# A change to a kernel

A Trainium2 kernel in Tile. Each change is traced through the code before it is run; then its result is given, and at the end why.

## The inputs

From the reference program:

~~~python
D_MODEL = 1024
BATCH = 1
SEQ = 1024
DEPTH = 1
DEC_BATCH = 8
DEC_SEQ = 1
PAST_LEN = 8192
PAGE_SIZE = 128
SSM_WIDTH = D_MODEL // 2
SSM_GROUP = 16
SSM_GROUPS = SSM_WIDTH // SSM_GROUP
SSM_STATE = 64
SGU_WIDTH = D_MODEL // 2
SGU_CHUNK = 128
SGU_HEADS = 4
SGU_HEAD_DIM = SGU_WIDTH // SGU_HEADS
D_FF = 4 * D_MODEL
PLE_DIM = 256
IN_COLS = SSM_WIDTH + 2 * SGU_WIDTH + 2 * D_MODEL
DN_ALPHA = float((2 * DEPTH) ** 0.25)
DN_BETA = float((8 * DEPTH) ** -0.25)
LN_EPS = 1e-5
kernel_name = "s5_gmlp_gated_hybrid_step"
_first_inputs = setup_inputs
_narrow_inputs = setup_inputs
~~~

The reference program's inputs, by name, type and shape:

~~~text
x_prompt: float32 [1, 1024, 1024]
x_sample: float32 [8, 1, 1024]
state_ssm_re: float32 [1, 8, 32, 64]
state_ssm_im: float32 [1, 8, 32, 64]
p_prompt: float32 [1, 1, 1024, 256]
p_sample: float32 [1, 8, 1, 256]
w_in: float32 [1, 1024, 3584]
b_in: float32 [1, 3584]
ssm_lambda_re: float32 [1, 32, 64]
ssm_lambda_im: float32 [1, 32, 64]
ssm_log_dt: float32 [1, 32]
ssm_b_re: float32 [1, 32, 64, 16]
ssm_b_im: float32 [1, 32, 64, 16]
ssm_c_re: float32 [1, 32, 16, 64]
ssm_c_im: float32 [1, 32, 16, 64]
ssm_d: float32 [1, 512]
w_glu: float32 [1, 512, 512]
b_glu: float32 [1, 512]
sgu_ln_g: float32 [1, 512]
sgu_ln_b: float32 [1, 512]
sgu_w: float32 [1, 4, 128, 128]
sgu_b: float32 [1, 4, 128]
w_branch_a: float32 [1, 512, 1024]
w_branch_b: float32 [1, 512, 1024]
w_out: float32 [1, 1024, 1024]
b_out: float32 [1, 1024]
ln1_g: float32 [1, 1024]
ln1_b: float32 [1, 1024]
w_up: float32 [1, 1024, 4096]
b_up: float32 [1, 4096]
w_down: float32 [1, 4096, 1024]
b_down: float32 [1, 1024]
w_ple: float32 [1, 256, 1024]
w_ple_gate: float32 [1, 1024, 1024]
b_ple_gate: float32 [1, 1024]
ln2_g: float32 [1, 1024]
ln2_b: float32 [1, 1024]
~~~

## The kernel

This version passes the check below. Parts that the changes do not touch are left out, as marked.

~~~python
from contextlib import ExitStack
import math
import numpy as np
import concourse.bass as bass
import concourse.tile as tile
from concourse import mybir
from concourse._compat import with_exitstack
F32 = mybir.dt.float32
F32R = mybir.dt.float32r
I32 = mybir.dt.int32
AF = mybir.ActivationFunctionType
ALU = mybir.AluOpType
PSUM = bass.MemoryType.PSUM
DRAM = bass.MemoryType.DRAM
D = 1024
SEQ = 1024
NS = 8
NTOK = SEQ + NS
NT = 3
TT = NTOK // NT
KD = D // 128
DFF = 4096
FB = DFF // 128
G = 32
ALPHA = float(2.0 ** 0.25)
# ... lines 26 to 31 stand in the diff
def _layout():
    n = 0
    for name, w in (
        ("b_ua", 4), ("b_ub", 4), ("b_v", 4), ("b_ga", 8), ("b_gb", 8), ("b_glu", 4), ("b_out", 8),
        ("ln1_g", 8), ("ln1_b", 8), ("b_up", FB), ("b_down", 8), ("b_pg", 8),
        ("ln2_g", 8), ("ln2_b", 8), ("lam_re", 16), ("lam_im", 16), ("log_dt", 16),
        ("ssm_d", 16), ("w00", 4), ("sb0", 4),
    ):
        _COLS[name] = (n, w)
        n += w
    return n
NVEC = _layout()
@with_exitstack
def hybrid_step_kernel(ctx: ExitStack, tc: tile.TileContext, i, o):
    nc = tc.nc
    V = nc.vector
    S = nc.scalar
# ... lines 49 to 60 stand in the diff
        return p.tile([128, NTOK] if shape is None else shape, dt, tag=tag, name=name or tag)
    def stt(eng, out, in0, sc, in1, op0, op1):
        eng.scalar_tensor_tensor(out=out, in0=in0, scalar=sc, in1=in1, op0=op0, op1=op1)
    def tt(eng, out, a, b, op):
        eng.tensor_tensor(out=out, in0=a, in1=b, op=op)
    def ts(eng, out, a, s1, s2, op0, op1):
        eng.tensor_scalar(out=out, in0=a, scalar1=s1, scalar2=s2, op0=op0, op1=op1)
    def ts1(eng, out, a, s1, op0):
        eng.tensor_scalar(out=out, in0=a, scalar1=s1, scalar2=None, op0=op0)
    vec = cpool.tile([128, NVEC], F32, tag="vec", name="vec")
    ident = cpool.tile([128, 128], F32, tag="ident", name="ident")
    ones = cpool.tile([128, 128], F32, tag="ones", name="ones")
    def col(name, j=0):
        n, _ = _COLS[name]
        return vec[:, n + j:n + j + 1]
    def cols(name):
        n, w = _COLS[name]
        return vec[:, n:n + w]
    def split(hi, lo, src, hi_eng="act"):
        if hi_eng == "act":
            S.activation(out=hi, in_=src, func=AF.Copy)
        else:
            V.tensor_copy(out=hi, in_=src)
        tt(V, lo, src, hi.bitcast(F32), ALU.subtract)
    def wsl(w, j):
        return (w[:, 0, j * 128:(j + 1) * 128], w[:, 1, j * 128:(j + 1) * 128])
    def mm3(out, ws, xs, t0, n, start=True, stop=True):
        last = len(ws) - 1
        for k in range(len(ws)):
            wh, wl = ws[k]
            xh, xl = xs[k]
            sl = slice(t0, t0 + n)
            T.matmul(out, wh, xh[:, sl], start=(start and k == 0), stop=False)
            T.matmul(out, wh, xl[:, sl], start=False, stop=False)
            T.matmul(out, wl, xh[:, sl], start=False, stop=(stop and k == last))
    def big():
        return psb.tile([128, 3, 512], F32, tag="big", name="big")
    def fv(ps):
        return ps[:, :, 0:TT]
    def f3(u):
        return u.rearrange("p (t n) -> p t n", t=NT)
    def mm_full(ws, xs, t0=0, n=NT):
        ps = big()
        last = len(ws) - 1
        for k in range(len(ws)):
            wh, wl = ws[k]
            ah, al = xs[k]
            for w_, x_, st_, sp_ in ((wh, ah, k == 0, False), (wh, al, False, False),
                                     (wl, ah, False, k == last)):
                for t in range(t0, t0 + n):
                    T.matmul(ps[:, t, 0:TT], w_, x_[:, t * TT:(t + 1) * TT], start=st_, stop=sp_)
        return ps
    class Stream:
        SPL, RAW = 3, 6
        def __init__(self):
            self.src, self.raw, self.tiles = [], {}, {}
            self.nd = self.ns = 0
        def dma(self, upto):
            while self.nd < len(self.src) and self.nd <= upto:
                raw = rawp.tile([128, 1024], F32, tag="raw", name="raw")
                nc.sync.dma_start(out=raw, in_=self.src[self.nd])
                self.raw[self.nd] = raw
                self.nd += 1
        def split(self, upto):
            while self.ns < len(self.src) and self.ns <= upto:
                self.dma(self.ns)
                w = hlp.tile([128, 2, 1024], F32R, tag="hl", name="hl")
                split(w[:, 0, :], w[:, 1, :], self.raw.pop(self.ns))
                self.tiles[self.ns] = w
                self.ns += 1
                self.dma(min(self.ns - 1 + 3, upto + 3))
        def get(self, idx):
            self.split(idx + self.SPL)
            return self.tiles.pop(idx)
    st = Stream()
    names = []
    def reg(name, ap):
        names.append(name)
        st.src.append(ap)
    for m in range(4):
        reg(("ua", m), i["w_ua"][m])
    for m in range(16):
        reg(("gate", m), i["w_gate"][m])
    for m in range(4):
        reg(("v", m), i["w_v"][m])
    for m in range(4):
        reg(("ub", m), i["w_ub"][m])
    for m in range(2):
        reg(("glu", m), i["w_glu"][m])
    for m in range(8):
        reg(("pab", m), i["w_pab"][m])
# ... lines 152 to 175 stand in the diff
    ud = [dram.tile([128, NTOK], F32, tag=f"ud{k}", name=f"ud{k}") for k in range(4)]
    yd = [dram.tile([128, NTOK], F32, tag=f"yd{k}", name=f"yd{k}") for k in range(4)]
    kp = [dram.tile([16, 8, 240], F32, tag=f"kp{k}", name=f"kp{k}") for k in range(4)]
    gd = [dram.tile([128, NTOK], F32, tag=f"gd{k}", name=f"gd{k}") for k in range(16)]
    xh = [unit(f"A{k}", F32R, name=f"xh{k}") for k in range(KD)]
    xl = [unit(f"A{8 + k}", F32R, name=f"xl{k}") for k in range(KD)]
    xs = list(zip(xh, xl))
    ssm_ctx = ExitStack()
    sp = ssm_ctx.enter_context(tc.tile_pool(name="ssm", bufs=1))
    sp2 = ssm_ctx.enter_context(tc.tile_pool(name="ssm2", bufs=2))
    xtags = ["O", "T", "M", "Y", "O", "T", "L", "Sst"]
    xn = [0]
    xraw = {}
    def dma_x(t, k0, n):
        tg = xtags[xn[0] % 8]
        raw = (sp2 if tg in "OT" else sp).tile([128, n, TT], F32, tag=tg, name="xraw")
        xn[0] += 1
        nc.sync.dma_start(out=raw, in_=i["xT"][k0:k0 + n, :, t * TT:(t + 1) * TT].rearrange("k p n -> p k n"))
        xraw[t, k0] = raw
    def split_x(t, k0, n):
        sl = slice(t * TT, (t + 1) * TT)
        for j in range(n):
            k = k0 + j
            split(xh[k][:, sl], xl[k][:, sl], xraw[t, k0][:, j, :], "act" if k % 2 else "dve")
    V.memset(ones, 1.0 / D)
    wps = pss.tile([128, 512], F32, tag="sm", name="wps")
    for _ in range(11):
        T.matmul(wps[:, 0:128], ones, ones, start=True, stop=True)
    w0 = rawp.tile([128, 1024], F32, tag="raw", name="raw")
    h0_ = hlp.tile([128, 2, 1024], F32R, tag="hl", name="hl")
    for k in range(2):
        c = slice(k * 512, (k + 1) * 512)
        dma_x(0, k, 1)
        nc.sync.dma_start(out=w0[:, c], in_=i["w_ua"][0][:, c])
    for k in range(2):
        c = slice(k * 512, (k + 1) * 512)
        V.tensor_copy(out=xh[k][:, 0:TT], in_=xraw[0, k][:, 0, :])
        S.activation(out=h0_[:, 0, c], in_=w0[:, c], func=AF.Copy)
        tt(V, xl[k][:, 0:TT], xraw[0, k][:, 0, :], xh[k][:, 0:TT].bitcast(F32), ALU.subtract)
        tt(V, h0_[:, 1, c], w0[:, c], h0_[:, 0, c].bitcast(F32), ALU.subtract)
    st.tiles[0] = h0_
# ... lines 217 to 232 left out
    def uw_sl(m, k):
        c0 = (k % 2) * 512 + m * 128
# ... lines 235 to 239 left out
    cur = [None, 3]
# ... lines 241 to 246 left out
        S.activation(out=ubuf[m][:, t * TT:(t + 1) * TT], in_=r, func=AF.Identity, bias=col("b_ua", m))
    def ua_kouter(t):
        sl = slice(t * TT, (t + 1) * TT)
        rr = [region(t, m) for m in range(4)]
        for k in range(KD):
            for m in range(4):
                wh, wl = uw_sl(m, k)
# ... lines 254 to 264 left out
    for m in range(4):
        r_ = region(1, m)
        mm3(r_, [uw_sl(m, k) for k in range(KD)], xs, TT, TT)
# ... lines 268 to 278 left out
    def sm(shape=(128, 16), dt=F32, tag=None):
        cnt[0] += 1
        return sp.tile(list(shape), dt, tag=tag or f"s{cnt[0]}", name=f"s{cnt[0]}")
# ... lines 282 to 302 left out
        V.tensor_copy(out=ki, in_=k)
# ... lines 304 to 357 left out
    V.reciprocal(out=den, in_=den)
# ... lines 359 to 398 left out
    V.tensor_copy(out=er[:, 1, :], in_=pwr[:, 8, :])
    V.tensor_copy(out=ei[:, 1, :], in_=pwi[:, 8, :])
# ... lines 401 to 408 left out
    def setup_dve(q):
# ... lines 410 to 412 left out
        for g2 in range(2):
            pr = slice(64 * g2, 64 * g2 + 64)
# ... lines 415 to 447 left out
        for ri, src in enumerate((car, nai)):
# ... lines 449 to 453 left out
        ps = pss.tile([128, 512], F32, tag="sm", name="kps")
# ... lines 455 to 460 left out
        S.activation(out=kz[:, :, 1:8, :], in_=psv[:, :, 1:8, :], func=AF.Copy)
# ... lines 462 to 468 left out
        Tt = sp2.tile([128, 8, 128], F32, tag="T", name="Tt")
# ... lines 470 to 476 left out
            ps = pss.tile([128, 512], F32, tag="sm", name="tps")
# ... lines 478 to 481 left out
    def load_u(q):
        U = sp2.tile([128, 8, UC], F32, tag="U", name="U")
        Uq[q] = U
        src = ud[q].rearrange("(g c) x -> c g x", g=8)
# ... lines 486 to 497 left out
    def ssm_S(q):
# ... lines 499 to 501 left out
        done = 0
        for n in (3, 3, 2):
            ps = pss.tile([128, 512], F32, tag="sm", name="sps")
# ... lines 505 to 539 left out
        V.tensor_copy(out=cr_[:, 0, :], in_=er[:, 8, :])
        V.tensor_copy(out=cr_[:, 1, :], in_=ei[:, 8, :])
# ... lines 542 to 552 left out
        V.tensor_copy(out=C[:, :, :, 1:17], in_=Lv[:, :, :, :, 7])
# ... lines 554 to 558 left out
        V.tensor_copy(out=outst[:, :, g8], in_=C[:, :, :, 16])
# ... lines 560 to 591 left out
    def ssm_y(q):
        Hst = stS[q // 2]
        Y = sp.tile([128, 8, HC], F32, tag="Y", name="Y")
        done = 0
        for n in (3, 3, 2):
            ps = pss.tile([128, 512], F32, tag="sm", name="yps")
# ... lines 598 to 605 left out
        dst = yd[q].rearrange("(g c) x -> c g x", g=8)
# ... lines 607 to 612 left out
    for mp in range(2):
# ... lines 614 to 622 left out
    def gate_tile(m, t):
        if t == 0:
            gps[m] = (W("gate", m), big())
        w, ps = gps[m]
        mm3(ps[:, t, 0:TT], [wsl(w, k) for k in range(KD)], xs, t * TT, TT)
        if t == NT - 1:
            sg = unit(f"T{m % 2}", name="sg")
            S.activation(out=f3(sg), in_=fv(ps), func=AF.Sigmoid,
                         bias=col("b_ga" if m < 8 else "b_gb", m % 8))
# ... lines 632 to 668 left out
    for slot in range(48):
# ... lines 670 to 674 left out
    pools["B"] = ctx.enter_context(tc.tile_pool(name="unitsB", bufs=1))
# ... lines 676 to 685 left out
    RS_K = -0.375 * C1 ** 5
    def rsqrt_(y, x, a, b):
        yi = y.bitcast(I32)
        V.tensor_scalar(out=yi, in0=x.bitcast(I32), scalar1=1, scalar2=None,
                        op0=ALU.logical_shift_right)
        ts(V, yi, yi, -1.0, 1595932665.0, ALU.mult, ALU.add)
        tt(V, a, y, y, ALU.mult)
        tt(V, b, a, x, ALU.mult)
        stt(V, y, b, -2.38924456, y, ALU.add, ALU.mult)
        tt(V, a, y, y, ALU.mult)
        tt(V, b, a, x, ALU.mult)
        stt(V, a, b, -RS_A, b, ALU.add, ALU.mult)
        stt(V, y, a, RS_B, y, ALU.add, ALU.mult)
# ... lines 699 to 708 left out
    def y_in(m):
        r_ = unit(f"T{m % 2}", name="yr")
        nc.sync.dma_start(out=r_, in_=yd[m])
        S.activation(out=yt[m][:, 0:SEQ].rearrange("p (n s j) -> p s n j", s=8, n=8),
                     in_=r_[:, 0:SEQ].rearrange("p (s n j) -> p s n j", s=8, n=8),
                     func=AF.Gelu_apprx_tanh)
        S.activation(out=yt[m][:, SEQ:NTOK], in_=r_[:, SEQ:NTOK], func=AF.Gelu_apprx_tanh)
# ... lines 716 to 718 left out
        ps = mm_full([wsl(w, k) for k in range(KD)], xs)
        u = unit(f"B{m}", name=f"vf{m}")
        S.activation(out=f3(u), in_=fv(ps), func=AF.Gelu_apprx_tanh, bias=col("b_v", m))
# ... lines 722 to 729 left out
        ps = pss.tile([128, 512], F32, tag="sm", name="vps")
# ... lines 731 to 733 left out
        S.activation(out=v, in_=ps[0:np_, :], func=AF.Copy)
        V.bn_stats(out=vst[0:np_, n, :], in_=v)
        V.bn_aggr(out=vmv[0:np_, n, :], in_=vst[0:np_, n, :])
# ... lines 737 to 755 left out
        ps = big()
# ... lines 757 to 773 left out
        ps = big()
# ... lines 775 to 793 left out
        S.activation(out=f3(ubt[m]), in_=fv(ps), func=AF.Gelu_apprx_tanh, bias=col("b_ub", m))
# ... lines 795 to 807 left out
    for m in range(4):
        if m % 2 == 0:
            w = W("glu", m // 2)
        ps = mm_full([wsl(w, 4 * (m % 2) + k) for k in range(4)], yhl)
        sg = unit(f"T{m % 2}", name="sg")
        S.activation(out=f3(sg), in_=fv(ps), func=AF.Sigmoid, bias=col("b_glu", m))
# ... lines 814 to 821 left out
    mg = []
# ... lines 823 to 843 left out
    def ln_steps(src, t0, n, total, tmpu, gname, bname, fin):
        sl = slice(t0, t0 + n)
        y = total[:, sl]
        a, b, x = (tmpu[:, k * TT:k * TT + n] for k in range(3))
        pm = pss.tile([128, 512], F32, tag="sm", name="mps")
        mean = pm[:, 0:n]
        T.matmul(mean, ones, total[:, sl], start=True, stop=True)
        for m in range(8):
            tt(V, src[m][:, sl], src[m][:, sl], mean, ALU.subtract)
            part, eng = ((y, P), (x, V))[m % 2]
            if m < 2:
                S.activation(out=part, in_=src[m][:, sl], func=AF.Square)
            else:
                sq = (a, b)[m % 2]
                S.activation(out=sq, in_=src[m][:, sl], func=AF.Square)
                tt(eng, part, part, sq, ALU.add)
            if m % 4 == 3:
                yield
        yield
        pv = pss.tile([128, 512], F32, tag="sm", name="vps")
        var = pv[:, 0:n]
        T.matmul(var, ones, y, start=True, stop=False)
        T.matmul(var, ones, x, start=False, stop=True)
        yield
        ts1(V, x, var, EPS, ALU.add)
        rsqrt_(y, x, a, b)
        yield
        for m in range(8):
            s_ = src[m][:, sl]
            stt(V, s_, s_, col(gname, m), y, ALU.mult, ALU.mult)
            S.activation(out=s_, in_=s_, func=AF.Identity, scale=RS_K, bias=col(bname, m))
            if fin is not None:
                fin(m, sl)
            if m % 4 == 3:
                yield
    def ln_last(src, t0, n, total, tmpu, gname, bname, fin, step_):
        sl = slice(t0, t0 + n)
        xs_ = [s_[:, sl] for s_ in src]
        a, b, x = (tmpu[:, k * TT:k * TT + n] for k in range(3))
        d2, dl = (tmpv[:, k * TT:k * TT + n] for k in range(2))
        y, ssq = total[:, sl], tmpv[:, 2 * TT:2 * TT + n]
        q4, q5, q6 = (tmpw[:, k * TT:k * TT + n] for k in range(3))
        if step_ < 7:
            if step_ == 4:
                pm = pss.tile([128, 512], F32, tag="sm", name="mps")
                T.matmul(pm[:, 0:n], ones5, y, start=True, stop=True)
                V.tensor_copy(out=dl, in_=pm[:, 0:n])
            for m in (range(5) if step_ == 4 else (step_,)):
                tt(V, xs_[m], xs_[m], dl, ALU.subtract)
                sq = (ssq, a, b, a, q4, q5, q6)[m]
                S.activation(out=sq, in_=xs_[m], func=AF.Square)
                if 0 < m < 4:
                    tt(P, ssq, ssq, sq, ALU.add)
                elif m > 4:
                    tt(V, q4, q4, sq, ALU.add)
            return
        pm = pss.tile([128, 512], F32, tag="sm", name="mps")
        pv = pss.tile([128, 512], F32, tag="sm", name="vps")
        tt(V, xs_[7], xs_[7], dl, ALU.subtract)
        S.activation(out=b, in_=xs_[7], func=AF.Square)
        for m in (5, 6):
            T.matmul(pm[:, 0:n], ones, xs_[m], start=(m == 5), stop=False)
        for k, sq in enumerate((ssq, q4)):
            T.matmul(pv[:, 0:n], ones, sq, start=(k == 0), stop=False)
        T.matmul(pm[:, 0:n], ones, xs_[7], start=False, stop=True)
        T.matmul(pv[:, 0:n], ones, b, start=False, stop=True)
        S.activation(out=d2, in_=pm[:, 0:n], func=AF.Square)
        S.activation(out=dl, in_=pm[:, 0:n], func=AF.Copy)
        stt(V, x, pv[:, 0:n], EPS, d2, ALU.add, ALU.subtract)
        for m in range(8):
            tt(P, xs_[m], xs_[m], dl, ALU.subtract)
        rsqrt_(y, x, a, b)
        for m in range(8):
            stt(V, xs_[m], xs_[m], col(gname, m), y, ALU.mult, ALU.mult)
            if m in (7,):
                ts(V, xs_[m], xs_[m], RS_K, col(bname, m), ALU.mult, ALU.add)
            else:
                S.activation(out=xs_[m], in_=xs_[m], func=AF.Identity, scale=RS_K, bias=col(bname, m))
            fin(m, sl)
    class Queue:
        def __init__(self):
            self.q = []
        def add(self, gen):
            self.q.append(gen)
        def pull(self, n=1):
            while n and self.q:
                try:
                    next(self.q[0])
                    n -= 1
                except StopIteration:
                    self.q.pop(0)
# ... lines 935 to 1109 stand in the diff
    def kslices(w, nm):
        k, n = w.shape
        return np.ascontiguousarray(
            w.reshape(k // 128, 128, n // 128, 128).transpose(2, 1, 0, 3)).reshape(n // 128, 128, k)
    def colv(v):
        return v.reshape(-1, 128).T
    d = {}
    def order(x):
        return x.reshape(8, 16, CH, -1).transpose(0, 2, 1, 3).reshape(SEQ, -1)
    xp = order(A["x_prompt"][0])
    X = np.concatenate([xp, A["x_sample"][:, 0, :]], axis=0)
    d["xT"] = np.ascontiguousarray(X.T).reshape(KD, 128, NTOK)
    pp = order(A["p_prompt"][0, 0])
    PP = np.concatenate([pp, A["p_sample"][0, :, 0, :]], axis=0)
    d["pT"] = np.ascontiguousarray(PP.T).reshape(2, 128, NTOK)
    w_in = A["w_in"][0]
    d["w_ua"] = w_in[:, 0:512].reshape(4, 2, 128, 512).transpose(0, 2, 1, 3).reshape(4, 128, 1024)
    d["w_ub"] = kslices(w_in[:, 512:1024], 4)
    d["w_v"] = kslices(w_in[:, 1024:1536], 4)
    d["w_gate"] = kslices(w_in[:, 1536:3584], 16)
    d["w_glu"] = kslices(A["w_glu"][0], 4).reshape(2, 2, 128, 512).transpose(0, 2, 1, 3).reshape(2, 128, 1024)
# ... lines 1131 to 1142 stand in the diff
    vec = np.zeros((128, NVEC), f)
    def put(name, v, rows=128):
        n, w = _COLS[name]
        vec[:rows, n:n + w] = v
    put("b_ua", colv(b_in[0:512]))
    put("b_ub", colv(b_in[512:1024]))
    put("b_v", colv(b_in[1024:1536]))
    put("b_ga", colv(b_in[1536:2560]))
    put("b_gb", colv(b_in[2560:3584]))
    put("b_glu", colv(A["b_glu"][0]))
    for n in ("b_out", "ln1_g", "ln1_b", "b_up", "b_down", "ln2_g", "ln2_b"):
        put(n, colv(A[n][0]))
    put("b_pg", colv(A["b_ple_gate"][0]))
    put("lam_re", sep(A["ssm_lambda_re"][0]))
    put("lam_im", sep(A["ssm_lambda_im"][0]))
    put("log_dt", sep(np.repeat(A["ssm_log_dt"][0][:, None], 64, axis=1)))
    put("ssm_d", A["ssm_d"][0].reshape(16, 2, 16).transpose(1, 2, 0).reshape(32, 16), 32)
    put("w00", A["sgu_w"][0][:, 0, 0][None, :])
    put("sb0", A["sgu_b"][0][:, 0][None, :])
    d["vec"] = vec
    def sepb(x):
        return x.reshape(16, 2, 64, 16).transpose(1, 2, 0, 3).reshape(128, 16, 16)
# ... lines 1165 to 1167 left out
    def seph(x):
        return x.reshape(NS, 16, 2, 64).transpose(2, 3, 1, 0).reshape(128, 16, NS)
# ... lines 1170 to 1172 left out
    perm = np.arange(128).reshape(16, 8).T.reshape(128)
    sb = A["sgu_b"][0][:, perm].reshape(512)
    bc = np.concatenate([A["sgu_ln_g"][0], A["sgu_ln_b"][0], sb])
    d["bcv"] = np.repeat(bc[None, :], 128, axis=0)
    wt = A["sgu_w"][0][:, perm][:, :, perm].transpose(2, 0, 1).reshape(128, 512)
    mask = np.tril(np.ones((128, 128), f))[perm][:, perm].T
    d["sgu_w"] = np.concatenate([wt, mask], axis=1)
    return {k: np.ascontiguousarray(v, dtype=f) for k, v in d.items()}
_OUTS = {"o_y": (KD, 128, NTOK), "o_state": (128, 2, 16), "o_sstate": (128, 2, 16, NS), "o_v": (NS, 512)}
# ... lines 1182 to 1201 left out
~~~

## The check

Each version is built for the chip and then run in the instruction-level simulator with its race detector on. The run must end, and the outputs must be finite and agree with the reference within bounds. A version can fail by a data race, a semaphore race, a deadlock, NaN or inf, wrong values, a read of memory that it has not written, or a refusal by the build. The simulator fills memory that was never written with NaN and refuses most reads of bytes that still belong to an earlier tile. Tile gives a tile its slot at its first write; tiles of one tag take their slots in the order in which the code first writes them, while other ready work may be reordered; a deadlock over slots is found when the kernel is built. The race detector takes semaphore waits and drains, with what follows from them, as order. Queue order serves between TensorE's matmuls and transposes, except in the row-tile case below; on another engine it does not order a compute instruction's write after an earlier compute instruction's read, whatever the distance. It also counts as data races, when nothing orders them, two engines on one PSUM bank and 32-partition quadrant, reads included; two matmuls from different row tiles of one tiling mode into one bank and quadrant; and two Pool instructions in which different Q7 cores both read or both write the same 16 partitions, the cores being counted from each operand's start partition. A wait on an engine's compute instruction covers its earlier compute instructions. Most reads of SBUF or PSUM bytes last written under another tensor's name are refused, padding included.

## Change 1, to the kernel above

~~~diff
--- before.py
+++ after.py
@@ -26,6 +26,8 @@
 EPS = 1e-5
 CH = 8
 NCH = SEQ // CH
+HF = NTOK // 2
+QT = HF // 2
 UC = NCH + 2 * NS
 HC = NCH + NS
 _COLS = {}
@@ -49,12 +51,13 @@
     P = nc.gpsimd
     T = nc.tensor
     cpool = ctx.enter_context(tc.tile_pool(name="const", bufs=1))
-    rawp = ctx.enter_context(tc.tile_pool(name="raw", bufs=3))
+    rawp = ctx.enter_context(tc.tile_pool(name="raw", bufs=4))
     hlp = ctx.enter_context(tc.tile_pool(name="hl", bufs=4))
     dram = ctx.enter_context(tc.tile_pool(name="dram", bufs=1, space=DRAM))
     ua_pool = ctx.enter_context(tc.tile_pool(name="unitsA", bufs=1))
     pss = ctx.enter_context(tc.tile_pool(name="pss", bufs=2, space=PSUM))
-    psb = ctx.enter_context(tc.tile_pool(name="psb", bufs=2, space=PSUM))
+    psb_ctx = ExitStack()
+    psb = psb_ctx.enter_context(tc.tile_pool(name="psb", bufs=2, space=PSUM))
     pools = {"A": ua_pool}
     def unit(tag, dt=F32, shape=None, name=None):
         p = pools["B"] if tag[0] == "B" else pools["A"]
@@ -152,24 +155,13 @@
     for p_ in range(2):
         for m in range(8):
             reg(("out", p_, m), i["w_out"][m])
-    for m in range(2):
-        reg(("ple", m), i["w_ple"][m])
-    for p_ in range(2):
-        for m in range(8):
-            reg(("pg", p_, m), i["w_pg"][m])
-    NG = FB // 4
-    for f in range(4):
-        reg(("up", f), i["w_up"][f])
-    for g in range(NG - 2):
-        reg(("up", 4 * g + 4), i["w_up"][4 * g + 4])
-        for mp in range(4):
-            reg(("down", g, mp), i["w_down"][g * 4 + mp])
-        for j in range(1, 4):
-            reg(("up", 4 * g + 4 + j), i["w_up"][4 * g + 4 + j])
-    for f in range(28, 32):
-        reg(("up", f), i["w_up"][f])
-    for m in range(4):
-        reg(("dl", m), i["w_dl"][m])
+    for m in range(8):
+        reg(("pg", 0, m), i["w_pg"][m])
+    PGO = (0, 4, 1, 5, 2, 6, 3, 7)
+    for j, m in enumerate(PGO):
+        if j % 4 == 0:
+            reg(("ple", j // 4), i["w_ple"][j // 4])
+        reg(("pg", 1, m), i["w_pg"][m])
     order = {n: k for k, n in enumerate(names)}
     def W(*name):
         return st.get(order[name])
@@ -935,175 +927,457 @@
         def drain(self):
             self.pull(1 << 30)
     lnq = Queue()
+    psb_ctx.close()
+    psq = ctx.enter_context(tc.tile_pool(name="psq", bufs=3, space=PSUM))
+    def region2():
+        return psq.tile([128, 2, 512], F32, tag="q", name="q")
+    def rv(ps):
+        return ps[:, :, 0:QT]
+    def h2(u):
+        return u.rearrange("p (j n) -> p j n", j=2)
+    def mm_half(ps, ws, xs_, start=True, stop=True):
+        last = len(ws) - 1
+        for k in range(len(ws)):
+            wh, wl = ws[k]
+            ah, al = xs_[k]
+            for w_, x_, st_, sp_ in ((wh, ah, start and k == 0, False), (wh, al, False, False),
+                                     (wl, ah, False, stop and k == last)):
+                for j in range(2):
+                    T.matmul(ps[:, j, 0:QT], w_, x_[:, j * QT:(j + 1) * QT], start=st_, stop=sp_,
+                             skip_group_check=True)
     pre = [unit(f"A{m}", name=f"pre{m}") for m in range(8)]
     ssum = unit("T0", name="ssum")
     tmpu = unit("T1", name="lnt")
     xtag = ["B12", "B17", "B18", "B19"]
     xrs = {}
     passes = [(p_, m) for p_ in range(2) for m in range(8)]
-    tiles = {0: (0, 1), 1: (1, 2)}
-    def mm_pass(ws, xs_, t0, n):
-        if n > 1:
-            return mm_full(ws, xs_, t0, n)[:, t0:t0 + n, 0:TT]
-        r_ = big()[:, 0, 0:TT]
-        mm3(r_, ws, xs_, t0 * TT, TT)
-        return r_.unsqueeze(1)
+    half = lambda p_: slice(p_ * HF, (p_ + 1) * HF)
+    quarter = lambda j: slice(j * QT, (j + 1) * QT)
     def load_xr(j):
         if j < len(passes):
             p_, m = passes[j]
-            t0, n = tiles[p_]
             xr = unit(xtag[j % 4], name="xr")
-            nc.sync.dma_start(out=xr[:, 0:n * TT], in_=i["xT"][m][:, t0 * TT:(t0 + n) * TT])
+            nc.sync.dma_start(out=xr[:, 0:HF], in_=i["xT"][m][:, half(p_)])
             xrs[j] = xr
+    b1tags = {(0, m): t_ for m, t_ in enumerate(
+        ["A12", "A13", "A14", "A15", "B8", "B9", "B10", "B11"])}
+    b1tags.update({(1, m): t_ for m, t_ in enumerate(
+        ["A8", "A9", "A10", "A11", "B0", "B1", "B2", "B3"])})
+    xb = {}
+    def x1_split(m, sl):
+        p_ = sl.start // HF
+        if (p_, m) not in xb:
+            xb[p_, m] = unit(b1tags[p_, m], F32R, [128, 2, HF], name=f"xb{p_}_{m}")
+        o_ = slice(sl.start - p_ * HF, sl.stop - p_ * HF)
+        u = xb[p_, m]
+        split(u[:, 0, o_], u[:, 1, o_], pre[m][:, sl], "act" if m % 2 else "dve")
+    def xops(tiles):
+        return [(u[:, 0, :], u[:, 1, :]) for u in tiles]
     load_xr(0)
     load_xr(1)
     for j, (p_, m) in enumerate(passes):
         w = W("out", p_, m)
         load_xr(j + 2)
-        t0, n = tiles[p_]
-        sl = slice(t0 * TT, (t0 + n) * TT)
-        xr = xrs.pop(j)[:, 0:n * TT]
+        sl = half(p_)
+        xr = xrs.pop(j)[:, 0:HF]
         S.activation(out=xr, in_=xr, func=AF.Identity, scale=ALPHA, bias=col("b_out", m))
-        ps = mm_pass([wsl(w, k) for k in range(KD)], mg, t0, n)
-        v3 = lambda u: u.rearrange("p (t n) -> p t n", n=TT)
-        tt(V, v3(pre[m][:, sl]), ps, v3(xr), ALU.add)
+        ps = region2()
+        mm_half(ps, [wsl(w, k) for k in range(KD)], [(a[:, sl], b[:, sl]) for a, b in mg])
+        tt(V, h2(pre[m][:, sl]), rv(ps), h2(xr), ALU.add)
         if m == 1:
             tt(P, ssum[:, sl], pre[0][:, sl], pre[1][:, sl], ALU.add)
         elif m > 1:
             tt(P if m < 7 else V, ssum[:, sl], ssum[:, sl], pre[m][:, sl], ALU.add)
         if p_ == 0 and m == 7:
-            lnq.add(ln_steps(pre, 0, TT, ssum, tmpu, "ln1_g", "ln1_b", None))
-            cur[1] = 3
+            for q in range(2):
+                lnq.add(ln_steps(pre, q * QT, QT, ssum, tmpu, "ln1_g", "ln1_b", x1_split))
         if p_ == 1:
-            lnq.pull(1)
+            lnq.pull(2)
+    lnq.drain()
+    for q in range(2, 4):
+        lnq.add(ln_steps(pre, q * QT, QT, ssum, tmpu, "ln1_g", "ln1_b", x1_split))
+    acctags = ["B4", "B5", "B6", "B7", "B13", "B14", "B15", "B16"]
     ph = []
     for k in range(2):
-        praw = unit(f"B{8 + k}", name=f"praw{k}")
+        praw = unit(acctags[6 + k], name=f"praw{k}")
         nc.sync.dma_start(out=praw, in_=i["pT"][k])
-        a, b = unit(f"A{12 + k}", F32R, name=f"ph{k}"), unit(f"A{14 + k}", F32R, name=f"pl{k}")
+        a, b = unit(xtag[2 * k], F32R, name=f"ph{k}"), unit(xtag[2 * k + 1], F32R, name=f"pl{k}")
         split(a, b, praw)
         ph.append((a, b))
-    x1tags = ["B0", "B1", "B2", "B3", "B4", "B5", "B6", "B7", "A8", "A9", "A10", "A11",
-              "B13", "B14", "B15", "B16"]
-    x1hl = [(unit(x1tags[2 * m], F32R, name=f"x1h{m}"), unit(x1tags[2 * m + 1], F32R, name=f"x1l{m}"))
-            for m in range(8)]
-    acctags = ["B10", "B11", "B8", "B9", "B12", "B17", "B18", "B19"]
     acc = [unit(acctags[m], name=f"acc{m}") for m in range(8)]
+    accd = [dram.tile([128, NTOK], F32, tag=f"accd{m}", name=f"accd{m}") for m in range(8)]
+    def pg(p_, m):
+        w = W("pg", p_, m)
+        ps = region2()
+        mm_half(ps, [wsl(w, k) for k in range(KD)], xops([xb[p_, k] for k in range(KD)]))
+        S.activation(out=h2(acc[m][:, half(p_)]), in_=rv(ps), func=AF.Sigmoid, bias=col("b_pg", m))
+    for m in range(8):
+        pg(0, m)
+        lnq.pull(3)
     lnq.drain()
-    def x1_split(m, sl):
-        split(x1hl[m][0][:, sl], x1hl[m][1][:, sl], pre[m][:, sl], "act" if m % 2 else "dve")
+    ttags = [["T0", "T1", "B4", "B13"], ["A0", "A4", "B5", "B14"], ["A1", "A5", "B6", "B15"],
+             ["A2", "A6", "B7", "B16"]]
+    acctags = ["B4", "B5", "B6", "B7", "B13", "B14", "B15", "B16"]
+    xq = {n: [None] * 4 for n in ("11", "21", "22", "T1", "T2", "T3", "T4")}
+    for k in range(4):
+        xq["11"][k], xq["21"][k], xq["22"][k] = xb[0, k], xb[0, k + 4], xb[1, k + 4]
+    def x1_comb(k):
+        b11, b12 = pre[k][:, half(0)], pre[k][:, half(1)]
+        b21, b22 = pre[k + 4][:, half(0)], pre[k + 4][:, half(1)]
+        tt(V, b11, b12, b11, ALU.subtract)
+        tt(V, b12, b22, b12, ALU.subtract)
+        tt(V, b22, b22, b11, ALU.subtract)
+        tt(V, b21, b21, b22, ALU.subtract)
+        for n, src, tg in zip(("T1", "T2", "T3", "T4"), (b11, b22, b12, b21), ttags[k]):
+            u = unit(tg, F32R, [128, 2, HF], name=f"x{n}_{k}")
+            split(u[:, 0, :], u[:, 1, :], src, "act" if n in ("T1", "T3") else "dve")
+            xq[n][k] = u
+    for j, m in enumerate(PGO):
+        if j % 4 == 0:
+            wp = W("ple", j // 4)
+        pg(1, m)
+        for p_ in range(2):
+            ps = region2()
+            mm_half(ps, [wsl(wp, 2 * (j % 4) + k) for k in range(2)],
+                    [(a[:, half(p_)], b[:, half(p_)]) for a, b in ph])
+            tt(V, h2(acc[m][:, half(p_)]), h2(acc[m][:, half(p_)]), rv(ps), ALU.mult)
+        stt(V, acc[m], pre[m], ALPHA, acc[m], ALU.mult, ALU.add)
+        nc.sync.dma_start(out=accd[m], in_=acc[m])
+        if j % 2:
+            x1_comb(m - 4)
+    PROD = {"P1": "11", "P2": "21", "P3": "22", "P4": "T4", "P5": "T1", "P6": "T2", "P7": "T3"}
+    hd = [dram.tile([7, 2, 128, HF], F32, tag=f"hd{k}", name=f"hd{k}") for k in range(8)]
+    HD = {"11": 0, "21": 1, "22": 2, "T1": 3, "T3": 4, "T2": 5, "T4": 6}
+    C5 = slice(0, 512)
+    D5 = slice(512, 1024)
+    UPO = [("P1", 0, C5), ("P5", 0, D5), ("P6", 1, C5), ("P3", 1, D5), ("P7", 2, C5), ("P2", 2, D5),
+           ("P4", 3, D5)]
+    NP = FB // 2
+    wq = {}
+    done = [0]
+    def raw_():
+        return rawp.tile([128, 1024], F32, tag="raw", name="raw")
+    def hl_():
+        return hlp.tile([128, 2, 1024], F32R, tag="hl", name="hl")
+    upr = {}
+    def up_prep(n):
+        p, t = n // 4, n % 4
+        if t == 0:
+            ra, rb, rc, rd = (raw_() for _ in range(4))
+            upr[p] = (ra, rb, rc, rd)
+            nc.sync.dma_start(out=ra[:, C5], in_=i["w_up"][p][:, C5])
+            nc.sync.dma_start(out=rd, in_=i["w_up"][p + NP])
+            nc.sync.dma_start(out=rc[:, D5], in_=i["w_up"][p][:, D5])
+        ra, rb, rc, rd = upr[p]
+        if t == 0:
+            tt(V, ra[:, D5], rd[:, C5], rd[:, D5], ALU.add)
+        elif t == 1:
+            tt(V, rb[:, C5], ra[:, D5], ra[:, C5], ALU.subtract)
+            tt(V, rb[:, D5], rc[:, D5], rb[:, C5], ALU.subtract)
+        elif t == 2:
+            tt(V, rc[:, C5], ra[:, C5], rd[:, C5], ALU.subtract)
+        w = hl_()
+        c = D5 if t == 3 else slice(0, 1024)
+        split(w[:, 0, c], w[:, 1, c], (ra, rb, rc, rd)[t][:, c])
+        wq[n] = w
+    def up_ahead(n):
+        while done[0] < 4 * NP and done[0] <= n:
+            up_prep(done[0])
+            done[0] += 1
+    free = ["A3", "A7"] + [b1tags[1, k] for k in range(4)] + xtag
+    ptags, htags = free[0:2], (free[2:6], free[6:10])
+    def up_pair(p):
+        tg = htags[p % 2]
+        hA, hB, tA, tB = (unit(tg[k], F32, [128, 2, HF], name=nm)
+                          for k, nm in enumerate(("hA", "hB", "tA", "tB")))
+        pu = unit(ptags[0], F32, [128, 2, HF], name="pu")
+        p5 = unit(ptags[1], F32, [128, 2, HF], name="p5")[:, 0]
+        p1s, u2s = pu[:, 0], pu[:, 1]
+        b1, b2 = col("b_up", p), col("b_up", p + NP)
+        a, c, b = region2(), region2(), region2()
+        ps = {"P1": a, "P6": a, "P7": a, "P4": a, "P5": c, "P3": c, "P2": b}
+        for nm, t, cs_ in UPO:
+            up_ahead(4 * p + t + 3)
+            w = wq[4 * p + t]
+            c0 = cs_.start
+            mm_half(ps[nm], [(w[:, 0, c0 + 128 * k:c0 + 128 * k + 128],
+                              w[:, 1, c0 + 128 * k:c0 + 128 * k + 128]) for k in range(4)],
+                    xops(xq[PROD[nm]]), start=nm in ("P1", "P5", "P2"))
+            r_ = rv(ps[nm])
+            if nm == "P1":
+                S.activation(out=h2(p1s), in_=r_, func=AF.Copy)
+            elif nm == "P5":
+                S.activation(out=h2(p5), in_=r_, func=AF.Copy)
+            elif nm == "P6":
+                S.activation(out=h2(u2s), in_=r_, func=AF.Copy)
+            elif nm == "P3":
+                stt(V, h2(hA[:, 1]), r_, b1, h2(u2s), ALU.add, ALU.add)
+            elif nm == "P7":
+                stt(V, h2(hB[:, 1]), r_, b2, h2(p5), ALU.add, ALU.add)
+            elif nm == "P2":
+                stt(V, h2(hA[:, 0]), r_, b1, h2(p1s), ALU.add, ALU.add)
+                stt(V, hA, hA, 0.0, hA, ALU.max, ALU.mult)
+            else:
+                S.activation(out=h2(hB[:, 0]), in_=r_, func=AF.Identity, bias=b2)
+                stt(V, hB, hB, 0.0, hB, ALU.max, ALU.mult)
+        for k in range(4):
+            wq.pop(4 * p + k)
+        d_ = hd[p // 2]
+        put = lambda q, n, src: nc.gpsimd.dma_start(
+            out=d_[q:q + n, p % 2].rearrange("q p n -> p q n"), in_=src)
+        tt(P, tA[:, 0], hA[:, 1], hA[:, 0], ALU.subtract)
+        put(0, 1, hA[:, 0:1])
+        tt(P, tA[:, 1], hB[:, 1], hA[:, 1], ALU.subtract)
+        tt(P, tB[:, 0], hB[:, 1], tA[:, 0], ALU.subtract)
+        put(3, 2, tA)
+        tt(P, tB[:, 1], hB[:, 0], tB[:, 0], ALU.subtract)
+        put(1, 2, hB)
+        put(5, 2, tB)
+    for p in range(NP):
+        up_pair(p)
+    DNO = ["P1", "P2", "P6", "P7", "P4", "P5", "P3"]
+    s1d = [dram.tile([128, 1024], F32, tag=f"s1d{k}", name=f"s1d{k}") for k in range(8)]
+    s2d = [dram.tile([128, 1024], F32, tag=f"s2d{k}", name=f"s2d{k}") for k in range(8)]
+    pools_free = [f"A{k}" for k in range(16)] + ["T0", "T1"] + [f"B{k}" for k in range(20)]
+    acc2tags = ["A3", "A7"] + [b1tags[1, k] for k in range(4)] + ["B12", "B17"]
+    rest = [t_ for t_ in pools_free if t_ not in acc2tags]
+    utags, rtags, xrtags, ntags = rest[0:2], rest[2:5], rest[5:8], rest[8:]
+    NH = len(ntags)
+    acc = []
     for m in range(8):
-        x1_split(m, slice(0, TT))
-    for t in (1, 2):
-        lnq.add(ln_steps(pre, t * TT, TT, ssum, tmpu, "ln1_g", "ln1_b", x1_split))
-    for m in range(8):
-        if m % 4 == 0:
-            w = W("ple", m // 4)
-        ps = mm_full([wsl(w, 2 * (m % 4) + k) for k in range(2)], ph)
-        S.activation(out=f3(acc[m]), in_=fv(ps), func=AF.Copy)
-        lnq.pull(1)
-    for j, (p_, m) in enumerate(passes):
-        w = W("pg", p_, m)
-        t0, n = tiles[p_]
-        if p_ == 1 and m == 0:
-            lnq.drain()
-        ps = mm_pass([wsl(w, k) for k in range(KD)], x1hl, t0, n)
-        sl = slice(t0 * TT, (t0 + n) * TT)
-        sg = unit("A12" if m % 2 else "A13", name="sg")
-        S.activation(out=f3(sg)[:, t0:t0 + n, :], in_=ps, func=AF.Sigmoid, bias=col("b_pg", m))
-        tt(V, acc[m][:, sl], acc[m][:, sl], sg[:, sl], ALU.mult)
-        S.activation(out=pre[m][:, sl], in_=pre[m][:, sl], func=AF.Identity, scale=ALPHA,
-                     bias=col("b_down", m))
-        tt(V, acc[m][:, sl], acc[m][:, sl], pre[m][:, sl], ALU.add)
-        if p_ == 0:
-            lnq.pull(1)
-    htags = [(f"A{2 * j}", f"A{2 * j + 1}") for j in range(4)] + [("A12", "A13"), ("A14", "A15")]
-    hs = {}
-    def up(f, defer=False):
-        w = W("up", f)
-        ps = mm_full([wsl(w, k) for k in range(KD)], x1hl)
-        r_ = unit("T0" if f % 2 else "T1", name="relu")
-        S.activation(out=f3(r_), in_=fv(ps), func=AF.Relu, bias=col("b_up", f))
-        tt(V, r_, r_, r_, ALU.mult)
-        if defer:
+        u = unit(acc2tags[m], name=f"acb{m}")
+        nc.sync.dma_start(out=u, in_=accd[m])
+        acc.append(u)
+    us = [unit(utags[k], F32, [128, 2, HF], name=f"us{k}") for k in range(2)]
+    usl = [us[m // 2][:, m % 2] for m in range(4)]
+    wn = [0]
+    wdn = {}
+    xrn = [0]
+    def xraw_():
+        xrn[0] += 1
+        return unit(xrtags[xrn[0] % 3], F32, [128, 1024], name="rawx")
+    def dn_src(m, j, kh):
+        return i["w_dn"][m][:, j * 2048 + kh * 1024:j * 2048 + kh * 1024 + 1024]
+    def dn_raw(pr, mp, kh, own=False):
+        def ld(src, extra=False):
+            r_ = xraw_() if extra and not own else raw_()
+            nc.sync.dma_start(out=r_, in_=src)
             return r_
-        up_split(f, r_, htags[f % 6])
-    def up_split(f, r_, tags):
-        a, b = unit(tags[0], F32R, name="hh"), unit(tags[1], F32R, name="hl_")
-        split(a, b, r_)
-        hs[f] = (a, b)
-    def down(g):
-        for m in range(8):
-            if m % 2 == 0:
-                w = W("down", g, m // 2)
-            ps = mm_full([wsl(w, 4 * (m % 2) + k) for k in range(4)], [hs[4 * g + k] for k in range(4)])
-            tt(V, f3(acc[m]), f3(acc[m]), fv(ps), ALU.add)
-    for f in range(4):
-        up(f)
-    for g in range(NG - 2):
-        up(4 * g + 4)
-        down(g)
-        for j in range(1, 4):
-            up(4 * g + 4 + j)
-    up(28)
-    up(29)
-    late = [(f, up(f, True)) for f in (30, 31)]
-    for (f, r_), tags in zip(late, (("B0", "B1"), ("B2", "B3"))):
-        up_split(f, r_, tags)
-    sum2 = unit("B13", name="sum2")
-    tmp2 = unit("B14", name="lnt2")
-    tmpv = unit("B15", name="lnt3")
-    tmpw = unit("T0", name="lnt4")
-    ones5 = unit("B16", shape=[128, 128], name="ones5")
-    V.memset(ones5, 1.0 / 640.0)
-    sum_ = lambda m, sl, eng: tt(eng, sum2[:, sl], acc[0][:, sl] if m == 1 else sum2[:, sl],
-                                 acc[m][:, sl], ALU.add)
-    wd = {}
-    for m in range(4):
-        w = W("dl", m)
-        wd[m] = (w[:, 0, :], w[:, 1, :])
-    for m, tags in zip(range(4, 8), (("B4", "B5"), ("B6", "B7"), ("A8", "A9"), ("A10", "A11"))):
-        raw = rawp.tile([128, 1024], F32, tag="raw", name="rawd")
-        nc.sync.dma_start(out=raw, in_=i["w_dl"][m])
-        a, b = unit(tags[0], F32R, name="dh"), unit(tags[1], F32R, name="dl")
-        split(a[:, 0:1024], b[:, 0:1024], raw)
-        wd[m] = (a, b)
-    hk = [hs[24 + k] for k in range(8)]
-    LT = NTOK // 4
-    def dmm(r_, m, t0, ks):
-        for k in ks:
-            c = slice(k * 128, (k + 1) * 128)
-            wh, wl = wd[m][0][:, c], wd[m][1][:, c]
-            xh_, xl_ = hk[k][0][:, t0:t0 + LT], hk[k][1][:, t0:t0 + LT]
-            T.matmul(r_, wh, xh_, start=(k == 0), stop=False)
-            T.matmul(r_, wh, xl_, start=False, stop=False)
-            T.matmul(r_, wl, xh_, start=False, stop=(k == 7))
+        if pr == "P1":
+            return ld(dn_src(mp, 0, kh))
+        if pr == "P2":
+            return ld(dn_src(mp, 1, kh))
+        if pr == "P4":
+            return ld(dn_src(mp + 4, 1, kh))
+        if pr == "P5":
+            return ld(s1d[2 * mp + kh])
+        if pr == "P6":
+            r1 = ld(dn_src(mp + 4, 0, kh), True)
+            r2 = ld(dn_src(mp + 4, 1, kh))
+            r3 = ld(dn_src(mp, 0, kh), True)
+            tt(V, r1, r1, r2, ALU.add)
+            nc.sync.dma_start(out=s1d[2 * mp + kh], in_=r1)
+            tt(V, r2, r1, r3, ALU.subtract)
+            nc.sync.dma_start(out=s2d[2 * mp + kh], in_=r2)
+            return r2
+        if pr == "P7":
+            r1 = ld(dn_src(mp, 0, kh))
+            r2 = ld(dn_src(mp + 4, 0, kh), True)
+        else:
+            r1 = ld(dn_src(mp, 1, kh))
+            r2 = ld(s2d[2 * mp + kh], True)
+        tt(V, r1, r1, r2, ALU.subtract)
+        return r1
+    seq = [(pr, mp, kh) for pr in DNO for mp in range(4) for kh in range(2)]
+    def dn_ahead(n, last=len(seq)):
+        while wn[0] < last and wn[0] <= n:
+            r_ = dn_raw(*seq[wn[0]])
+            w = hl_()
+            split(w[:, 0, :], w[:, 1, :], r_)
+            wdn[wn[0]] = (w[:, 0, :], w[:, 1, :])
+            wn[0] += 1
+    hn = [0]
+    hraw = {}
+    hop = {}
+    def h_load(n):
+        if n >= 56 or n in hraw:
+            return
+        r_ = unit(rtags[n % 3], F32, [128, 2, HF], name="hraw")
+        nc.sync.dma_start(out=r_, in_=hd[n % 8][HD[PROD[DNO[n // 8]]]].rearrange("s p n -> p s n"))
+        hraw[n] = r_
+    def h_prep(n):
+        if n >= 112:
+            return
+        h_load(n // 2)
+        u = unit(ntags[n % NH], F32R, [128, 2, HF], name="hop")
+        src = hraw[n // 2][:, n % 2]
+        if n % 4 == 3:
+            V.tensor_copy(out=u[:, 0, :], in_=src)
+        else:
+            S.activation(out=u[:, 0, :], in_=src, func=AF.Copy)
+        tt(P if n % 3 == 2 else V, u[:, 1, :], src, u[:, 0, :].bitcast(F32), ALU.subtract)
+        hop[n] = (u[:, 0, :], u[:, 1, :])
+        if n % 2:
+            hraw.pop(n // 2)
+            h_load(n // 2 + 1)
+            h_load(n // 2 + 2)
+    def h_ahead(n):
+        while hn[0] <= min(n, 111):
+            h_prep(hn[0])
+            hn[0] += 1
     def ln2_out(m, sl):
         (nc.scalar if m in (5, 7) else nc.sync).dma_start(out=o["o_y"][m][:, sl], in_=acc[m][:, sl])
-    for t in range(4):
-        t0 = t * LT
-        sl = slice(t0, t0 + LT)
-        rg = {}
-        if t == 0:
-            for m in range(4):
-                rg[m] = (big()[:, 0, 0:LT] if m < 2 else
-                         pss.tile([128, 512], F32, tag="sm", name="one")[:, 0:LT])
-                dmm(rg[m], m, t0, range(6))
+    def kmm(r_, w, x_, st_, sp_):
+        wh, wl = w
+        xh_, xl_ = x_
+        T.matmul(r_, wh, xh_, start=st_, stop=False, skip_group_check=True)
+        T.matmul(r_, wh, xl_, start=False, stop=False, skip_group_check=True)
+        T.matmul(r_, wl, xh_, start=False, stop=sp_, skip_group_check=True)
+    def dn_unit(pi, mp):
+        pr = DNO[pi]
+        ps = region2()
+        for k in range(16):
+            n = (pi * 4 + mp) * 2 + k // 8
+            if k % 8 == 0:
+                dn_ahead(n + 3, 48)
+            w = wdn[n]
+            c = slice((k % 8) * 128, (k % 8) * 128 + 128)
+            wk = (w[0][:, c], w[1][:, c])
+            xk = hop[16 * pi + k]
+            for w_, x_, st_, sp_ in ((wk[0], xk[0], k == 0, False), (wk[0], xk[1], False, False),
+                                     (wk[1], xk[0], False, k == 15)):
+                for j in range(2):
+                    T.matmul(ps[:, j, 0:QT], w_, x_[:, quarter(j)], start=st_, stop=sp_,
+                             skip_group_check=True)
+            if mp == 3:
+                hop.pop(16 * pi + k)
+                h_ahead(16 * pi + k + NH)
+            if k % 8 == 7:
+                wdn.pop(n)
+        r_ = rv(ps)
+        A1, A2 = acc[mp], acc[mp + 4]
+        q1, q2 = half(0), half(1)
+        b1, b2 = col("b_down", mp), col("b_down", mp + 4)
+        u = usl[mp]
+        add = lambda dst: tt(V, h2(dst), h2(dst), r_, ALU.add)
+        if pr == "P1":
+            S.activation(out=h2(u), in_=r_, func=AF.Copy)
+            stt(V, h2(A1[:, q1]), r_, b1, h2(A1[:, q1]), ALU.add, ALU.add)
+        elif pr == "P2":
+            add(A1[:, q1])
+        elif pr == "P6":
+            add(u)
+            stt(V, A1[:, q2], u, b1, A1[:, q2], ALU.add, ALU.add)
+        elif pr == "P7":
+            add(u)
+            stt(V, A2[:, q1], u, b2, A2[:, q1], ALU.add, ALU.add)
+            stt(V, A2[:, q2], u, b2, A2[:, q2], ALU.add, ALU.add)
+        elif pr == "P4":
+            add(A2[:, q1])
+        elif pr == "P5":
+            add(A2[:, q2])
+            add(A1[:, q2])
+    h_ahead(NH - 1)
+    def sum_(ms, sl, first):
+        for k, m in enumerate(ms):
+            if first and k == 0:
+                continue
+            tt(P, sum2[:, sl], acc[ms[0]][:, sl] if first and k == 1 else sum2[:, sl],
+               acc[m][:, sl], ALU.add)
+    perm = [4, 5, 6, 7, 0, 1, 2, 3]
+    accp = [acc[m] for m in perm]
+    def ln_last(t0, n, step_):
+        sl = slice(t0, t0 + n)
+        xs_ = [s_[:, sl] for s_ in accp]
+        a, b, x = (tmp2[:, k * TT:k * TT + n] for k in range(3))
+        d2, dl = (tmpv[:, k * TT:k * TT + n] for k in range(2))
+        y, ssq = sum2[:, sl], tmpv[:, 2 * TT:2 * TT + n]
+        q4, q5, q6 = (tmpw[:, k * TT:k * TT + n] for k in range(3))
+        if step_ < 7:
+            if step_ == 4:
+                pm = pss.tile([128, 512], F32, tag="sm", name="mps")
+                T.matmul(pm[:, 0:n], ones5, y, start=True, stop=True)
+                V.tensor_copy(out=dl, in_=pm[:, 0:n])
+            for m in (range(5) if step_ == 4 else (step_,)):
+                tt(V, xs_[m], xs_[m], dl, ALU.subtract)
+                sq = (ssq, a, b, a, q4, q5, q6)[m]
+                S.activation(out=sq, in_=xs_[m], func=AF.Square)
+                if 0 < m < 4:
+                    tt(P, ssq, ssq, sq, ALU.add)
+                elif m > 4:
+                    tt(V, q4, q4, sq, ALU.add)
+            return
+        pm = pss.tile([128, 512], F32, tag="sm", name="mps")
+        pv = pss.tile([128, 512], F32, tag="sm", name="vps")
+        tt(V, xs_[7], xs_[7], dl, ALU.subtract)
+        S.activation(out=b, in_=xs_[7], func=AF.Square)
+        for m in (5, 6):
+            T.matmul(pm[:, 0:n], ones, xs_[m], start=(m == 5), stop=False)
+        for k, sq in enumerate((ssq, q4)):
+            T.matmul(pv[:, 0:n], ones, sq, start=(k == 0), stop=False)
+        T.matmul(pm[:, 0:n], ones, xs_[7], start=False, stop=True)
+        T.matmul(pv[:, 0:n], ones, b, start=False, stop=True)
+        S.activation(out=d2, in_=pm[:, 0:n], func=AF.Square)
+        S.activation(out=dl, in_=pm[:, 0:n], func=AF.Copy)
+        stt(V, x, pv[:, 0:n], EPS, d2, ALU.add, ALU.subtract)
         for m in range(8):
-            if m in rg:
-                dmm(rg[m], m, t0, (6, 7))
+            tt(P, xs_[m], xs_[m], dl, ALU.subtract)
+        rsqrt_(y, x, a, b)
+        for m in range(8):
+            stt(V, xs_[m], xs_[m], col("ln2_g", perm[m]), y, ALU.mult, ALU.mult)
+            if m in (7,):
+                ts(V, xs_[m], xs_[m], RS_K, col("ln2_b", perm[m]), ALU.mult, ALU.add)
             else:
-                rg[m] = big()[:, 0, 0:LT]
-                dmm(rg[m], m, t0, range(8))
-            tt(V, acc[m][:, sl], acc[m][:, sl], rg[m], ALU.add)
-            if 0 < m < (8 if t < 3 else 5):
-                sum_(m, sl, P if m < (7 if t < 3 else 4) else V)
-            lnq.pull(1)
-            if t == 3 and m >= 4:
-                ln_last(acc, t0, LT, sum2, tmp2, "ln2_g", "ln2_b", ln2_out, m)
-        lnq.drain()
-        if t < 3:
-            lnq.add(ln_steps(acc, t0, LT, sum2, tmp2, "ln2_g", "ln2_b", ln2_out))
+                S.activation(out=xs_[m], in_=xs_[m], func=AF.Identity, scale=RS_K,
+                             bias=col("ln2_b", perm[m]))
+            ln2_out(perm[m], sl)
+    for pi in range(5):
+        for mp in range(4):
+            dn_unit(pi, mp)
+    sum2 = unit(utags[0], name="sum2")
+    tmp2 = unit(utags[1], name="lnt2")
+    for q in range(2):
+        sum_(list(range(8)), quarter(q), True)
+        lnq.add(ln_steps(acc, q * QT, QT, sum2, tmp2, "ln2_g", "ln2_b", ln2_out))
+    for mp in range(4):
+        dn_unit(5, mp)
+        lnq.pull(5)
+    lnq.drain()
+    otags = [ntags[n % NH] for n in range(112, 96 + NH)] + xrtags[0:2]
+    assert len(otags) == 8
+    tmpv = unit(rtags[0], name="lnt3")
+    tmpw = unit(rtags[1], name="lnt4")
+    dn_ahead(51)
+    for n in range(52, 56):
+        r_ = dn_raw(*seq[n], own=True)
+        a, b = (unit(otags[2 * (n - 52) + k], F32R, [128, 1024], name="dh") for k in range(2))
+        split(a, b, r_)
+        wdn[n] = (a, b)
+    ones5 = unit(xrtags[2], shape=[128, 128], name="ones5")
+    V.memset(ones5, 1.0 / 640.0)
+    for q in range(2, 4):
+        sl = quarter(q)
+        sum_([4, 5, 6, 7], sl, True)
+        for mp in range(4):
+            r_ = region2()[:, 0, 0:QT]
+            for k in range(16):
+                w = wdn[48 + 2 * mp + k // 8]
+                c = slice((k % 8) * 128, (k % 8) * 128 + 128)
+                x_ = hop[96 + k]
+                kmm(r_, (w[0][:, c], w[1][:, c]),
+                    (x_[0][:, quarter(q - 2)], x_[1][:, quarter(q - 2)]), k == 0, k == 15)
+            tt(V, acc[mp][:, sl], acc[mp][:, sl], r_, ALU.add)
+            if q == 2:
+                sum_([mp], sl, False)
+                if mp == 3:
+                    lnq.add(ln_steps(acc, q * QT, QT, sum2, tmp2, "ln2_g", "ln2_b", ln2_out))
+            else:
+                lnq.pull(5)
+                if mp == 3:
+                    lnq.drain()
+                if mp == 0:
+                    tt(V, sum2[:, sl], sum2[:, sl], acc[0][:, sl], ALU.add)
+                ln_last(q * QT, QT, 4 + mp)
 def _prepare(a):
     f = np.float32
     A = {k: np.asarray(v) for k, v in a.items()}
@@ -1131,12 +1405,11 @@
     pa, pb = kslices(A["w_branch_a"][0], 8), kslices(A["w_branch_b"][0], 8)
     d["w_pab"] = np.concatenate([pa, pb], axis=2)
     d["w_out"] = kslices(A["w_out"][0], 8)
-    d["w_ple"] = kslices(A["w_ple"][0], 8).reshape(2, 4, 128, 256).transpose(0, 2, 1, 3).reshape(2, 128, 1024)
+    d["w_ple"] = kslices(A["w_ple"][0], 8)[[0, 4, 1, 5, 2, 6, 3, 7]].reshape(
+        2, 4, 128, 256).transpose(0, 2, 1, 3).reshape(2, 128, 1024)
     d["w_pg"] = kslices(A["w_ple_gate"][0], 8)
     d["w_up"] = kslices(A["w_up"][0], FB)
-    wd = A["w_down"][0].reshape(8, 4, 128, 4, 2, 128)
-    d["w_down"] = wd[:6].transpose(0, 3, 2, 4, 1, 5).reshape(24, 128, 1024)
-    d["w_dl"] = kslices(A["w_down"][0][3072:], 8)
+    d["w_dn"] = kslices(A["w_down"][0], 8)
     b_in = A["b_in"][0]
     def sep(x):
         return x.reshape(16, 2, 64).transpose(1, 2, 0).reshape(128, 16)
~~~

### Trace

1. The diff, hunk by hunk.
 - Constants HF = 516 and QT = 258.
 - `raw` goes from 3 to 4 slots; `psb` gets its own ExitStack.
 - Stream order: pg(0,·), then ple/pg(1,·) interleaved by PGO; up, down and dl leave the stream.
 - Tail: `psq` (3 slots of 2 banks), half-token passes, `xb` operands, `accd`/`hd`/`s1d`/`s2d` in DRAM, a seven-product scheme for up and down, new tags for acc, hop, sums and LN scratch.
 - `_prepare`: reordered w_ple, whole w_dn.

2. PSUM. `pss` has 2 banks and `psb` 2×3 = 6, which makes 8. `psb_ctx.close()` precedes `psq`, 3 × [128,2,512] fp32 = 6 banks, again 8. Printed code after the close calls only `region2()` and `pss.tile`. Each `ps[:, j, 0:QT]` is 1032 bytes in its own bank.

3. SBUF. Printed tags A0–15, T0–1 and B0–19: 38 × 4128 = 156864 bytes. hl is 4 × 8192 = 32768, raw 4 × 4096 = 16384. vec (192 columns, 768), ident and ones (512 each) give 1792. The sum is 207808 against about 208 KiB usable (where the Trainium skill puts trn2 after the descriptor scratch), leaving about 5,000. Other constants, and the ssm pools that precede `unitsB`, are in left-out lines, so this total cannot be completed. No refusal follows from the printed lines.

4. Does `x1_split` take tags that `mg` still holds? In pass 1 the LN of half 0 writes `xb[0,m]` to A12–A15 and B8–B11 while `mg` is read. The lines that place `mg` are left out. pre, T0/T1 and xtag are occupied in the old code at the same point, leaving 24 tags. mg's 16 operands fit beside these eight, but the printed lines do not prove it. `xb[1,·]` (A8–A11, B0–B3) is written only by generators added after the last mg matmul.

5. LN generators yield seven times. Two are added at j=7 and `pull(2)` over eight passes supplies 16, then a drain. Slices `k*TT:k*TT+258` fit 1032 columns. Half 0 of pre is normalised while half 1 is written, so columns are disjoint.

6. Could holding `wp` deadlock hl? Let ple be index i. get(i) splits i..i+3 and fills four slots; get(i+1) asks for i+4 while ple stays in use until the fourth m. The split of i+4 waits for a slot, but i+1 is already split, and its matmuls need only xb and PSUM. They may run ahead and free i+1 for i+4. Likewise i+2 frees one for i+5. Index i+4 is needed last and has its slot by then. No cycle.

7. `x1_comb(k)` after odd j (m = 4,5,6,7). k=0 writes T0, T1, B4, B13: LN scratch is drained, and acc[0] and acc[4] have gone to accd. k=1 takes A0, A4, whose last readers are comb 0's splits, and B5, B14. k=3 takes A2, A6. In place: T1 = B12−B11, T3 = B22−B12, T2 = B22−T1, and b21 becomes B21−T2, a negated T4. pre[m] has already entered acc by `stt`.

8. Up weights. ra = [A11 | A21+A22], rb = [S2 | A12−S2], rc = [A11−A21 | A12], rd = [A21 | A22]. For t=3 only D5 is split and only D5 is read. Raw tiles: four per pair; the next pair's ra is written after t=3, after the last reads of the old. hl: at t=1 `up_ahead(4p+4)` needs the slot of 4p, whose P1 and P5 matmuls precede it.

9. Up products. a holds P1, then +P6, +P7, +P4; c holds P5, then +P3; b holds P2. Only P1, P5, P2 pass `start=True`; on the written bits described by the Trainium skill, later matmuls then add. The ACT copies of P1 and P6 are reads of the same tile before the next write, so Tile orders them. hA[1] = P5+P3+P1+P6, hB[1] = P1+P6+P7+P5, hA[0] = P2+P1, hB[0] = P1+P6+P7+P4 with T4 negated: signs agree. Each stt has one PSUM input. Pool touches only SBUF.

10. `hd`. Slots 0 (B11), 1–2 (hB: 21, 22), 3–4 (tA: T1, T3), 5–6 (tB: T2, T4) match HD. Every slot is written before down loads it, as tracked DRAM tiles.

11. Down tags. rest has 30: utags A0, A1; rtags A2, A4, A5; xrtags A6, A12, A13; ntags 22. Hop n+22 reuses slot n, requested after n's mp=3 matmul. Trip pi=0: hops 0–21 are ready. pi=3: the previous product has requested up to 69, needed 48–63. pi=5, k=9 requests 111, the last. hraw rotates by three and loads n//2+2 after n//2 is read.

12. Down weights. P6 writes s1d and s2d; P5 and P3 read them later in DNO order. P7 = A11−A21, P3 = A12−S2. u runs P1, U2, U3; the four destinations receive C11, C12, C21, C22 with each bias once. Chunk k pairs with hop k.

13. Last phase. Half 0 is complete after P4, so its LN can begin before P5; sum2 and tmp2 take A0 and A1, last used by P7. otags: ntags of 112..117 (held by hops 90–95, finished) plus A6, A12: eight. 48–51 fill hl, 52–55 go to otags with `own=True`, so no xraw reuses A6 or A12 afterwards; ones5 in A13 follows the xraw reads.

14. Does `ln_last` collide with the queued LN in tmp2? At q=3, mp=0, `pull(5)` passes rsqrt_, the last use of a, b, x. Only then does step 4 write a and b. tmp2 is one tile, so engine order follows from tracked dependencies. sum2 holds five terms, matching 1/640 and perm; steps 5, 6, 7 take acc[1..3].

15. `_prepare`: w_ple in the order 0,4,1,5,2,6,3,7 matches PGO and `2*(j%4)+k`; w_dn is [8,128,4096] and `dn_src` ends at 4096.

16. Weighing. The riskiest new accesses are early `xb[0,·]` beside mg, whose placement is unseen, and the shared tmp2, closed by `pull(5)`. The 4 KiB raw growth stays open for want of printed totals. No printed line yields a fault, so a pass is forecast.

Verdict before the run: it passes the check (chance of passing: 77 in 100).

### Result

The version passed the check.

## Why change 1 passed

A near version deadlocked:

~~~text
DeadlockException: Deadlock detected!
Tile dh_13855 (needed by I-13857, InstActivation from kernel.py::84) is waiting for a slot of tag 'B10' of pool 'unitsB' (bufs=1); all of that tag's slots are held by hop_13686.
Tile dh_13864 (needed by I-13866, InstActivation from kernel.py::84) is waiting for a slot of tag 'B13' of pool 'unitsB' (bufs=1); all of that tag's slots are held by hop_13706.
Tile dh_13873 (needed by I-13875, InstActivation from kernel.py::84) is waiting for a slot of tag 'B15' of pool 'unitsB' (bufs=1); all of that tag's slots are held by hop_13726.
[cut]
~~~

From that version to this one:

~~~diff
--- before.py
+++ after.py
@@ -1159,7 +1159,7 @@
     def dn_src(m, j, kh):
         return i["w_dn"][m][:, j * 2048 + kh * 1024:j * 2048 + kh * 1024 + 1024]
-    def dn_raw(pr, mp, kh):
+    def dn_raw(pr, mp, kh, own=False):
         def ld(src, extra=False):
-            r_ = xraw_() if extra else raw_()
+            r_ = xraw_() if extra and not own else raw_()
             nc.sync.dma_start(out=r_, in_=src)
             return r_
@@ -1226,7 +1226,4 @@
             h_prep(hn[0])
             hn[0] += 1
-    sum2 = unit("T1", name="sum2") if "T1" in utags else None
-    LT = QT
-    lt = {}
     def ln2_out(m, sl):
         (nc.scalar if m in (5, 7) else nc.sync).dma_start(out=o["o_y"][m][:, sl], in_=acc[m][:, sl])
@@ -1338,5 +1335,4 @@
         for mp in range(4):
             dn_unit(pi, mp)
-    spare = [ntags[n % NH] for n in range(112, 112 + NH - 16)]
     sum2 = unit(utags[0], name="sum2")
     tmp2 = unit(utags[1], name="lnt2")
@@ -1348,15 +1344,16 @@
         lnq.pull(5)
     lnq.drain()
-    otags = [ntags[n % NH] for n in range(80, 96)]
+    otags = [ntags[n % NH] for n in range(112, 96 + NH)] + xrtags[0:2]
+    assert len(otags) == 8
     tmpv = unit(rtags[0], name="lnt3")
     tmpw = unit(rtags[1], name="lnt4")
-    ones5 = unit(rtags[2], shape=[128, 128], name="ones5")
-    V.memset(ones5, 1.0 / 640.0)
     dn_ahead(51)
     for n in range(52, 56):
-        r_ = dn_raw(*seq[n])
+        r_ = dn_raw(*seq[n], own=True)
         a, b = (unit(otags[2 * (n - 52) + k], F32R, [128, 1024], name="dh") for k in range(2))
         split(a, b, r_)
         wdn[n] = (a, b)
+    ones5 = unit(xrtags[2], shape=[128, 128], name="ones5")
+    V.memset(ones5, 1.0 / 640.0)
     for q in range(2, 4):
         sl = quarter(q)
~~~

The weak point is where the last four P3 weight pieces are placed. The final loop sweeps all sixteen operands `hop[96 + k]` for each `mp` and both `q`, so hops 96–111 stay live to the end. Its `mp` 2 and 3 matmuls need `wdn[52]` to `wdn[55]`, which are the `dh` tiles.

With `NH` = 22, those hops hold `ntags` slots 8–21, 0 and 1. The near version's `otags`, built from `range(80, 96)`, starts at slot 14. The eight tags used are therefore B10, B11, B13, B14, B15, B16, B18 and B19, held by hops 102–109.

This matches the message: `dh` waits on B10, B13 and B15, each held by a `hop`. The hops are released only by matmuls that need the `dh` tiles. The rule is in the message: a first write waits until the tag's slot is released, and `bufs=1` leaves no other slot.

The kept line, `range(112, 96 + NH)`, gives slots 2–7: T0, T1 and B0–B3. Hops 90–95 used these, and P5 finishes with them. `xrtags[0:2]` adds A6 and A12, so the eight tags need nothing from the final loop. The build found the near cycle, so no program reached a chip.

`own=True` also keeps the loads of pieces 52 to 55 off `xrtags`, which include those two tags. Dropping it alone was not run.

The trace in hindsight. The forecast was right. Step 13 decided it: `ntags` of 112..117, last held by hops 90–95, plus A6 and A12, make eight tags free before the final loop. Step 9's "Each stt has one PSUM input" is loose, since the two `stt` calls that square `hA` and `hB` read only SBUF.

Step 13 did not spell out the cycle that those tags avoid, and step 16 ranked `xb[0,·]` beside `mg` and the shared `tmp2` above it.

Steps 3 and 4 rested on left-out lines. The result settles that the build found room for the fourth `raw` slot and that `xb[0,·]` beside `mg` raised no error in this run.

To carry over. When late tiles borrow the tags of a rotating operand ring, compute modulo the ring size which tags the operands of the final loop still hold, and check that no borrowed tile is itself needed by that loop before it can release them.
